# A change to a kernel

A Trainium2 kernel in raw Bass. Each change is traced through the code before it is run; then its result is given, and at the end why.

## The inputs

From the reference program:

~~~python
D_MODEL = 1024
BATCH = 1
SEQ = 1024
DEPTH = 1
MIX_WIDTH = D_MODEL
HEAD_DIM = 64
ATT_WIDTH = MIX_WIDTH // 2
ATT_HEADS = ATT_WIDTH // HEAD_DIM
IDX_HEADS = 4
IDX_DIM = HEAD_DIM
TOPK_MAX = 256
Q_BLOCK = 128
ROPE_THETA = 10000.0
INDEXER_SCALE = (IDX_HEADS ** -0.5) * (IDX_DIM ** -0.5)
SSD_WIDTH = MIX_WIDTH - ATT_WIDTH
SSD_HEAD_DIM = 64
SSD_HEADS = SSD_WIDTH // SSD_HEAD_DIM
SSD_GROUPS = 2
D_STATE = 64
CONV_WIDTH = 4
CONV_CH = SSD_WIDTH + 2 * SSD_GROUPS * D_STATE
CHUNK = 128
N_GROUPS_MOE = 4
EXPERTS_PER_GROUP = 4
N_EXPERTS = N_GROUPS_MOE * EXPERTS_PER_GROUP
TOP_K_IN_GROUP = 2
EXPERT_FF = 256
ALPHA = (2 * DEPTH) ** 0.25
BETA = (8 * DEPTH) ** -0.25
LN_EPS = 1e-5
IN_SPLIT_SIZES = (ATT_WIDTH, HEAD_DIM, HEAD_DIM, IDX_HEADS * IDX_DIM, IDX_DIM, IDX_HEADS, SSD_WIDTH, CONV_CH, SSD_HEADS)
IN_WIDTH = sum(IN_SPLIT_SIZES)
IN_SPLIT_POINTS = tuple(int(v) for v in np.cumsum(IN_SPLIT_SIZES)[:-1])
DEPTH_2 = 2
GRID_W = 64
NA_WIN_H = 8
NA_WIN_W = 16
def setup_inputs(seed=0):
    out = dict(first_inputs(seed))
    for name, value in second_inputs(seed + 1).items():
        if name != "x":
            out[name + "_2"] = value
    return out
def setup_inputs(seed=0):
    import zlib
    import numpy as np
    out = dict(_drawn_inputs(seed))
    spreads = {}
    factors = {'b_route_group': 5.802, 'b_route_expert': 5.144, 'swa_sink_2': 8.0, 'mla_q_norm_2': 2.681}
    for name, (base, spread) in spreads.items():
        noise = np.random.default_rng([zlib.crc32(name.encode()), seed]).standard_normal(out[name].shape)
        drawn = base * np.exp(spread * noise) if base else spread * noise
        out[name] = jnp.asarray(drawn.astype(out[name].dtype))
    for name, factor in factors.items():
        out[name] = (out[name] * factor).astype(out[name].dtype)
    return out
~~~

## The kernel

This version passes the check below. Parts that the changes do not touch are left out, as marked.

~~~python
from contextlib import ExitStack
import numpy as np
import concourse.bass as bass
from concourse import mybir
F32 = mybir.dt.float32
F32R = mybir.dt.float32r
U32 = mybir.dt.uint32
ALU = mybir.AluOpType
ACT = mybir.ActivationFunctionType
AX = mybir.AxisListType
P = 128
S = 1024
D = 1024
T = S // P
KD = D // P
HALF = 512
# ... lines 17 to 21 left out
TOPK = 256
# ... lines 23 to 25 left out
EXPERTS = 16
# ... lines 27 to 46 left out
CAP = 128
HIDE = -1e30
TAKEN = -3e38
BLOCKS = (2 * S - EXPERTS) // P + EXPERTS
class Book:
    def __init__(self, nc):
        self.nc = nc
        self.before = None
        self.count = 0
class Stage:
# ... lines 57 to 60 left out
    def __enter__(self):
        book = self.book
        nc = book.nc
        book.count += 1
        self.own = ExitStack()
        self.sems = [self.own.enter_context(nc.semaphore(f"{n}_{book.count}")) for n in self.names]
        self.opened = ExitStack()
        block = self.opened.enter_context(nc.Block(no_gpsimd_drain=False))
        old = book.before.sems if book.before else []
# ... lines 70 to 77 left out
    def __exit__(self, kind, value, trace):
# ... lines 79 to 85 left out
        if self.book.before:
            self.book.before.own.close()
        self.book.before = self
        return False
class Chain:
    def __init__(self, eng, sem):
        self.eng, self.sem, self.n = eng, sem, 0
    def step(self, ins):
        ins.then_inc(self.sem, 1)
        self.n += 1
        self.eng.wait_ge(self.sem, self.n)
def tile(t, size=P):
    return slice(t * size, (t + 1) * size)
def spread(ap, shape):
    return ap.unsqueeze(len(shape) - 1).broadcast_to(shape)
def turn(book, ps, ident, rows, turned, width, gain=None, meanwhile=()):
    nc = book.nc
    chunks = width // P
    groups = [(c, h) for c in range(chunks) for h in range(2)]
    with Stage(book, "turned_full", "read_by_act", "read_by_dve", meanwhile=meanwhile) as (block, full, by_act, by_dve):
        @block.tensor
        def _(pe):
            for g, (c, h) in enumerate(groups):
# ... lines 109 to 118 left out
        def _(act):
            for g, (c, h) in enumerate(groups):
# ... lines 121 to 128 left out
        def _(dve):
            for g, (c, h) in enumerate(groups):
# ... lines 131 to 138 left out
def root_mean_squares(book, rows, segments, eps, stats, junk, source=None, meanwhile=()):
# ... lines 140 to 143 left out
    with Stage(book, "rows_in0", "rows_in1", "rows_in2", "rows_in3", "squares", "means", "roots", "dve_steps",
# ... lines 145 to 152 left out
        def _(act):
            for t in range(T):
                if source is not None:
                    act.wait_ge(rows_in[t // 2], 16)
                for j, (a, b) in enumerate(segments):
                    if t * n + j >= 2:
                        act.wait_ge(squares, t * n + j - 1)
                    nc.scalar.activation(junk[:, (t * n + j) % 2, 0:b - a], rows[:, t, a:b], ACT.Square,
                                         accum_out=ss[:, t, j:j + 1]).then_inc(squares, 1)
# ... lines 162 to 165 left out
        def _(dve):
            chain = Chain(dve, steps)
            dve.wait_ge(squares, T * n)
            for j, (a, b) in enumerate(segments):
                ins = nc.vector.tensor_scalar(ss[:, :, j], ss[:, :, j], 1.0 / (b - a), eps, ALU.mult, ALU.add)
                if j == n - 1:
                    ins.then_inc(means, 1)
                else:
                    chain.step(ins)
            dve.wait_ge(roots, 1)
            chain.step(nc.vector.reciprocal(root, root))
            for t in range(T):
                for j, (a, b) in enumerate(segments):
                    nc.vector.tensor_scalar(rows[:, t, a:b], rows[:, t, a:b], root[:, t, j:j + 1], None, ALU.mult)
def layer_norm(book, rows, gain, shift, stats, after):
    nc = book.nc
    by_pool, by_dve = range(3), range(3, T)
    with ExitStack() as ctx, Stage(book, "moments", "roots", "dve_steps", "centred", "pool_gained",
# ... lines 184 to 186 left out
        bn = ctx.enter_context(nc.sbuf_tensor(f"bn{book.count}", [P, T, 2, 6], F32))
        mv = ctx.enter_context(nc.sbuf_tensor(f"mv{book.count}", [P, T, 2], F32))
# ... lines 189 to 191 left out
        def _(dve):
            chain = Chain(dve, steps)
            for t in range(T):
                for h in range(2):
                    ins = nc.vector.bn_stats(bn[:, t, h, :], rows[:, t, tile(h, HALF)])
            chain.step(ins)
            for t in range(T):
                ins = nc.vector.bn_aggr(mv[:, t, :], bn[:, t, :, :])
            chain.step(ins)
# ... lines 201 to 210 left out
            for n, t in enumerate(by_dve):
# ... lines 212 to 236 left out
def turn_split(book, ps, ident, rows, high, low, width, gain=None):
    nc = book.nc
    groups = [(c, h) for c in range(width // P) for h in range(2)]
    with Stage(book, "turned_full", "high_ready", "low_ready") as (block, full, high_ready, low_ready):
        @block.tensor
        def _(pe):
            for g, (c, h) in enumerate(groups):
# ... lines 244 to 249 left out
        def _(act):
            for g, (c, h) in enumerate(groups):
# ... lines 252 to 258 left out
        def _(dve):
            for g, (c, h) in enumerate(groups):
# ... lines 261 to 268 left out
def split_products(nc, out, pairs):
    terms = [t for lh, ll, rh, rl in pairs for t in ((lh, rh), (lh, rl), (ll, rh))]
    for n, (left, right) in enumerate(terms):
        last = nc.tensor.matmul(out, left, right, start=(n == 0), stop=(n == len(terms) - 1))
    return last
def rotate(book, ps, turner, cos, sin, raw, chunks, parts=P):
    nc = book.nc
    order, chunks = chunks, len(chunks)
    with ExitStack() as ctx, Stage(book, "turned_full", "cos_done", "sin_done", "rotated") as (
            block, full, cos_done, sin_done, rotated):
        by_cos = ctx.enter_context(nc.sbuf_tensor(f"by_cos{book.count}", [P, 2, S], F32))
        by_sin = ctx.enter_context(nc.sbuf_tensor(f"by_sin{book.count}", [P, 2, S], F32))
        @block.tensor
        def _(pe):
            for n in range(chunks):
                if n >= 4:
                    pe.wait_ge(sin_done, n - 3)
                for h in range(2):
                    last = nc.tensor.matmul(ps[0:parts, 2 * (n % 4) + h, :], turner[0:parts, 0:parts],
                                            raw[0:parts, order[n], tile(h, HALF)], start=True, stop=True)
                last.then_inc(full, 1)
        @block.gpsimd
        def _(pool):
            for n in range(chunks):
                if n >= 2:
                    pool.wait_ge(rotated, n - 1)
                nc.gpsimd.tensor_tensor(by_cos[0:parts, n % 2, :], raw[0:parts, order[n], :], cos[0:parts, :],
                                        ALU.mult).then_inc(cos_done, 1)
        @block.vector
        def _(dve):
            for n in range(chunks):
# ... lines 300 to 307 left out
                nc.vector.tensor_tensor(raw[0:parts, order[n], :], by_cos[0:parts, n % 2, :], by_sin[0:parts, n % 2, :],
                                        ALU.add).then_inc(rotated, 1)
def attend(book, ps, ident, items, scale, widest):
    nc = book.nc
    N = len(items)
    groups = [(n, j) for n, item in enumerate(items) for j in range((item["keys"] // P + 3) // 4)]
    count = [len([1 for m, _ in groups if m == n]) for n in range(N)]
    first = [sum(count[:n]) for n in range(N)]
    by_act = [items[n]["add"] is not None or g % 2 == 0 for g, (n, _) in enumerate(groups)]
    def copied(eng, act_copied, dve_copied, g):
        if by_act[g]:
            eng.wait_ge(act_copied, sum(by_act[:g + 1]))
        else:
            eng.wait_ge(dve_copied, g + 1 - sum(by_act[:g + 1]))
    with ExitStack() as ctx, Stage(
# ... lines 323 to 326 left out
        sb = lambda name, shape: ctx.enter_context(nc.sbuf_tensor(f"{name}{book.count}", shape, F32))
# ... lines 328 to 335 left out
        def raw(n, a=0, b=P):
            flat = ps[:, 2 * (n % 2):2 * (n % 2) + 2, :].rearrange("p a b -> p (a b)")
            return flat[a:b, 0:items[n]["keys"]]
        @block.tensor
        def _(pe):
            def score(n):
# ... lines 342 to 344 left out
                for a, b, q, k in item["scores"]:
                    for h in range((item["keys"] + BANK - 1) // BANK):
                        lo, hi = h * BANK, min((h + 1) * BANK, item["keys"])
# ... lines 348 to 350 left out
            score(0)
            score(1)
            for n, item in enumerate(items):
                pe.wait_ge(probs_ready, n + 1)
                chunks = item["keys"] // P
                for j in range(count[n]):
# ... lines 357 to 363 left out
                if n + 2 < N:
                    score(n + 2)
                if n >= 2:
                    pe.wait_ge(written, n - 1)
                for j in range(count[n]):
# ... lines 369 to 377 left out
        def _(act):
            def exponentials(n):
# ... lines 380 to 386 left out
                source = logits[:, n % 2, 0:item["keys"]] if item["add"] else raw(n)
                nc.scalar.activation(probs[:, n % 2, 0:item["keys"]], source, ACT.Exp, scale=scale,
                                     bias=less[:, s4], accum_out=total[:, s4]).then_inc(probs_ready, 1)
# ... lines 390 to 393 left out
            for n, item in enumerate(items):
                for j in range(count[n]):
                    g = first[n] + j
                    if by_act[g]:
# ... lines 398 to 400 left out
                        w = min(4, item["keys"] // P - 4 * j) * P
# ... lines 402 to 406 left out
        def _(dve):
            chain = Chain(dve, steps)
            def maxima(n):
# ... lines 410 to 416 left out
                if item["add"]:
                    for a, b, add in item["add"]:
                        ins = nc.vector.tensor_tensor_reduce(
                            logits[a:b, n % 2, 0:item["keys"]], raw(n, a, b), add, 1.0, -3e38, ALU.add, ALU.max,
                            m[a:b, :])
                        if b < P:
                            ins.then_inc(steps, 1)
                            chain.n += 1
                    chain.step(ins)
# ... lines 426 to 431 left out
            def write(n):
# ... lines 433 to 439 left out
                dve.wait_ge(values_used, first[n] + count[n])
# ... lines 441 to 444 left out
            for n, item in enumerate(items):
                for j in range(count[n]):
                    g = first[n] + j
                    if not by_act[g]:
# ... lines 449 to 451 left out
                        w = min(4, item["keys"] // P - 4 * j) * P
# ... lines 453 to 456 left out
def project_index(book, ps, A, xt, raw, small):
    nc = book.nc
    with ExitStack() as ctx, Stage(book, "x_in0", "x_in1", "w_in", "w_rows_in", "full", "read") as (
            block, x_in0, x_in1, w_in, w_rows_in, full, read):
        x_in = [x_in0, x_in1]
        wt = ctx.enter_context(nc.sbuf_tensor("wt_index", [P, len(INDEX_CHUNKS), KD, P], F32))
        wr = ctx.enter_context(nc.sbuf_tensor("wr_small", [P, KD, SMALL], F32))
# ... lines 464 to 480 left out
                    last.then_inc(full, 1)
                    g += 1
            pe.wait_ge(w_rows_in, 16)
            for t in range(T):
                if g >= 8:
                    pe.wait_ge(read, g - 7)
                for k in range(KD):
                    last = nc.tensor.matmul(ps[:, g % 8, 0:SMALL], xt[:, k, tile(t)], wr[:, k, :],
                                            start=(k == 0), stop=(k == KD - 1))
                last.then_inc(full, 1)
                g += 1
        @block.scalar
        def _(act):
            g = 0
            for h in range(2):
                for chunk in INDEX_CHUNKS:
                    act.wait_ge(full, g + 1)
                    nc.scalar.activation(raw[:, chunk, tile(h, HALF)], ps[:, g, :], ACT.Copy).then_inc(read, 1)
                    g += 1
            for t in range(T):
                act.wait_ge(full, g + 1)
                nc.scalar.activation(small[:, t, :], ps[:, g % 8, 0:SMALL], ACT.Copy).then_inc(read, 1)
# ... lines 503 to 525 stand in the diff
        w_in = [w_in0, w_in1, w_in2]
        sb = lambda name, shape: ctx.enter_context(nc.sbuf_tensor(name, shape, F32))
        wt = sb("wt", [P, M, KD, P])
        wz = wt[:, 0:4, :, :].rearrange("p m k c -> p (m k c)").rearrange("p (k w) -> p k w", w=ROWS_Z)
# ... lines 530 to 537 stand in the diff
            for n, (a, b) in enumerate(pieces):
                sp.dma_start(wt[:, a:b], A["w_turned"][:, a:b]).then_inc(w_in[n], 16)
            sp.wait_ge(projected, 8)
            sp.dma_start(wz, A["w_rows_z"]).then_inc(w_z_in, 16)
        @block.gpsimd
        def _(pool):
            nc.gpsimd.memset(xbc[:, :, 0:CONV - 1], 0.0).then_inc(edge_zero, 1)
        @block.tensor
        def _(pe):
            n = 0
            for what, i in order:
                if what == "project":
                    m, part = groups[i]
                    if i >= 4:
                        pe.wait_ge(kept, i - 3)
                    if m is None:
                        pe.wait_ge(w_z_in, 16)
                    else:
                        pe.wait_ge(w_in[piece_of[m]], 16)
                    for k in range(KD):
                        if m is None:
                            lhs, rhs = xt[:, k, tile(part)], wz[:, k, :]
# ... lines 560 to 563 left out
                    continue
                keys = (i + 1) * P
                for h in range(IDX_HEADS):
# ... lines 567 to 569 left out
                    for b in range((keys + BANK - 1) // BANK):
                        lo, hi = b * BANK, min((b + 1) * BANK, keys)
# ... lines 572 to 574 left out
                    n += 1
        @block.scalar
        def _(act):
            n = 0
            for what, i in order:
                if what == "project":
                    m, part = groups[i]
                    act.wait_ge(projected, i + 1)
                    out = z[:, part, :] if m is None else chunks[m][:, tile(part, HALF)]
                    nc.scalar.activation(out, ps[:, 4 + i % 4, :], ACT.Copy).then_inc(kept, 1)
                    continue
                keys = (i + 1) * P
                for h in range(IDX_HEADS):
                    act.wait_ge(full, n + 1)
                    if n >= 4:
                        act.wait_ge(scored, n - 3)
                    flat = ps[:, 2 * (n % 2):2 * (n % 2) + 2, :].rearrange("p a b -> p (a b)")
                    nc.scalar.activation(relu[:, n % 4, 0:keys], flat[:, 0:keys], ACT.Relu).then_inc(positive, 1)
                    n += 1
        @block.vector
        def _(dve):
            chain = Chain(dve, steps)
# ... lines 597 to 612 stand in the diff
                        ins = nc.vector.tensor_scalar(sc, relu[:, n % 4, 0:keys], iw[:, t, h:h + 1], None, ALU.mult)
                    else:
                        ins = nc.vector.scalar_tensor_tensor(out=sc, in0=relu[:, n % 4, 0:keys],
                                                             scalar=iw[:, t, h:h + 1], in1=sc, op0=ALU.mult,
                                                             op1=ALU.add)
                    ins.then_inc(scored, 1)
# ... lines 619 to 628 stand in the diff
            block, taps_in, steps, summed, done):
        taps = ctx.enter_context(nc.sbuf_tensor("taps", [P, XBC_CHUNKS, CONV], F32))
        bias = ctx.enter_context(nc.sbuf_tensor("conv_bias", [P, XBC_CHUNKS], F32))
        acc = ctx.enter_context(nc.sbuf_tensor("conv_acc", [P, 2, S], F32))
        @block.sync
        def _(sp):
            sp.dma_start(taps[:, :, :], A["conv_w"]).then_inc(taps_in, 16)
            sp.dma_start(bias[:, :], A["conv_b"]).then_inc(taps_in, 16)
        @block.vector
        def _(dve):
            chain = Chain(dve, steps)
            dve.wait_ge(taps_in, 32)
            for m in range(XBC_CHUNKS):
                if m >= 2:
                    dve.wait_ge(done, m - 1)
                a = acc[:, m % 2, :]
                chain.step(nc.vector.tensor_scalar(a, xbc[:, m, 0:S], taps[:, m, 0:1], None, ALU.mult))
                for j in range(1, CONV):
                    ins = nc.vector.scalar_tensor_tensor(out=a, in0=xbc[:, m, j:j + S], scalar=taps[:, m, j:j + 1],
                                                         in1=a, op0=ALU.mult, op1=ALU.add)
                    if j < CONV - 1:
                        chain.step(ins)
                ins.then_inc(summed, 1)
        @block.scalar
        def _(act):
            act.wait_ge(taps_in, 32)
            for m in range(XBC_CHUNKS):
                act.wait_ge(summed, m + 1)
                nc.scalar.activation(mixed[:, m, :], acc[:, m % 2, :], ACT.Silu,
                                     bias=bias[:, m:m + 1]).then_inc(done, 1)
def state_space(book, ps, A, ident, ones, mixed, small, z, ssd):
# ... lines 660 to 662 left out
    with ExitStack() as ctx:
        sb = lambda name, shape: ctx.enter_context(nc.sbuf_tensor(name, shape, F32))
# ... lines 665 to 683 left out
        with Stage(book, "consts_in", "full", "read", "exp_a", "exp_x", "one_more", "logged", "dt_ready",
# ... lines 685 to 730 left out
            def _(dve):
# ... lines 732 to 742 left out
                chain.step(nc.vector.tensor_scalar(cum[:, :, :], u2[:, :, :], 0.0, None, ALU.is_equal))
# ... lines 744 to 760 left out
        with Stage(book, "a_upto_ready", "spans_full", "spans_ready", "pairs_full", "pairs_ready", "x_ready",
# ... lines 762 to 766 left out
            sb = lambda name, shape: inner.enter_context(nc.sbuf_tensor(name, shape, F32))
# ... lines 768 to 822 left out
            def _(act):
                for c in range(T):
# ... lines 825 to 827 left out
                    for h in range(H):
                        ins = nc.scalar.activation(spans[:, h, :], ps[:, h // 4, tile(h % 4)], ACT.Exp,
                                                   bias=less_cum[:, c, h:h + 1])
                    ins.then_inc(spans_ready, 1)
# ... lines 832 to 852 left out
            def _(dve):
# ... lines 854 to 856 left out
                for c in range(T):
# ... lines 858 to 882 left out
                    if c >= 1:
                        for g in range(2):
                            part = slice(g * 256, (g + 1) * 256)
                            ins = nc.vector.tensor_tensor(heads(yo[:, part]), heads(ps[:, 5 + 2 * g, 0:256]),
                                                          spread(grown[:, c, g * G:(g + 1) * G], [P, G, HD]),
                                                          ALU.mult)
                        chain.step(ins)
# ... lines 890 to 893 left out
        with Stage(book, "gates", "gated", "squares", "means", "roots", "dve_steps") as (
                block, gates, gated, squares, means, roots, steps), ExitStack() as inner:
            junk = inner.enter_context(nc.sbuf_tensor("junk2_ssd", [P, HALF], F32))
            @block.scalar
            def _(act):
                for c in range(T):
                    nc.scalar.activation(z[:, c, :], z[:, c, :], ACT.Silu).then_inc(gates, 1)
                for c in range(T):
                    act.wait_ge(gated, c + 1)
                    nc.scalar.activation(junk[:, :], ssd[:, c, :], ACT.Square,
                                         accum_out=ss[:, c:c + 1]).then_inc(squares, 1)
# ... lines 905 to 921 left out
def mix_out(book, ps, weights, high, low, residual_scale, rows, source, after=None):
    nc = book.nc
    units = [(h, slice(4 * q, 4 * q + 4)) for h in range(2) for q in range(2)]
    with ExitStack() as ctx, Stage(book, "w_in0", "w_in1", "w_in2", "w_in3", "rows_in", "high_ready", "low_ready",
# ... lines 926 to 928 left out
        w = ctx.enter_context(nc.sbuf_tensor(f"w_mix{book.count}", [P, 2, 4, HALF], F32))
        w_high = ctx.enter_context(nc.sbuf_tensor(f"w_high{book.count}", [P, KD, D], F32R))
        w_low = ctx.enter_context(nc.sbuf_tensor(f"w_low{book.count}", [P, KD, D], F32R))
        @block.sync
        def _(sp):
            for u, (h, ks) in enumerate(units):
# ... lines 935 to 944 left out
        def _(act):
            for u, (h, ks) in enumerate(units):
# ... lines 947 to 961 left out
        def _(dve):
            for u, (h, ks) in enumerate(units):
# ... lines 964 to 976 left out
def route_one(book, ps, A, turned, picked, weights):
    nc = book.nc
    GR, PER = 4, 4
    W = GR + EXPERTS
    with ExitStack() as ctx, Stage(book, "w_in", "bias_in", "full", "shifted", "exps", "dve_steps") as (
            block, w_in, bias_in, full, shifted, exps, steps):
        sb = lambda name, shape: ctx.enter_context(nc.sbuf_tensor(name, shape, F32))
# ... lines 984 to 1017 left out
        def _(dve):
            chain = Chain(dve, steps)
            def first_of(out, values, top):
                chain.step(nc.vector.tensor_tensor(out[:, :, :], values, spread(top, [P, T, 4]), ALU.is_equal))
# ... lines 1022 to 1027 left out
            for t in range(T):
                dve.wait_ge(full, t + 1)
                ins = nc.vector.tensor_tensor(logit[:, t, :], ps[:, t, 0:W], bias[:, :], ALU.add)
            chain.step(ins)
            groups = logit[:, :, 0:GR]
            chain.step(nc.vector.tensor_reduce(m[:, :], groups, AX.X, ALU.max))
            nc.vector.tensor_tensor(b[:, :, :], groups, spread(m[:, :], [P, T, GR]), ALU.subtract).then_inc(shifted, 1)
            first_of(onehot, groups, m[:, :])
# ... lines 1036 to 1047 left out
            chain.step(nc.vector.scalar_tensor_tensor(out=tmp[:, :, :], in0=pick[:, :, :], scalar=HIDE,
# ... lines 1049 to 1057 left out
            for n, of_four in enumerate((pick, both)):
# ... lines 1059 to 1061 left out
def place_tokens(book, ps, A, picked, ones, slots, block_tokens, block_expert):
    nc = book.nc
    E = EXPERTS
    with ExitStack() as ctx, Stage(book, "consts_in", "counted_ready", "sums_full", "onehots_ready", "tokens_full",
                                   "dve_steps") as (block, consts_in, counted_ready, sums_full, onehots_ready,
                                                    tokens_full, steps):
        sb = lambda name, shape: ctx.enter_context(nc.sbuf_tensor(name, shape, F32))
        upto = sb("upto_p", [P, P])
        count = sb("count", [P, P])
# ... lines 1071 to 1073 left out
        before = sb("before", [P, T, E])
# ... lines 1075 to 1083 left out
        at = sb("at", [P, 2 * T])
# ... lines 1085 to 1095 left out
        def _(sp):
            for to, what in ((upto, A["upto"]), (count, A["count"]), (eights, A["eights"]), (token, A["token"])):
# ... lines 1098 to 1112 left out
        def _(dve):
# ... lines 1114 to 1121 left out
            chain.step(nc.vector.memset(before[:, 0, :], 0.0))
            for t in range(1, T):
                chain.step(tt(before[:, t, :], before[:, t - 1, :], totals[:, t - 1, :], ALU.add))
            chain.step(tt(n_e[:, :], before[:, T - 1, :], totals[:, T - 1, :], ALU.add))
            chain.step(tt(pos[:, :, :], inclusive, both[:, :, :], ALU.subtract))
            chain.step(tt(pos[:, :, :], pos[:, :, :], before[:, :, :], ALU.add))
            chain.step(tt(over[:, :, :], spread(n_e[:, :], [P, E, 8]), eights[:, :].unsqueeze(1).broadcast_to([P, E, 8]),
                          ALU.is_gt))
# ... lines 1130 to 1134 left out
            chain.step(tt(past[:, :, :], spread(count[:, 0:BLOCKS], [P, BLOCKS, E]),
                          ends[:, :].unsqueeze(1).broadcast_to([P, BLOCKS, E]), ALU.is_ge))
            chain.step(nc.vector.tensor_reduce(expert[:, :], past[:, :, :], AX.X, ALU.add))
            chain.step(ts(block_expert[:, :], expert[:, :], float(E - 1), None, ALU.min))
            for n in range(2):
                chain.step(tt(prod[:, n, :, :], picked[:, n, :, :], pos[:, :, :], ALU.mult))
            chain.step(nc.vector.tensor_reduce(at[:, :], flat2(prod[:, :, :, :]), AX.X, ALU.add))
# ... lines 1142 to 1145 left out
            chain.step(tt(ge[:, :, :], spread(at[:, :], [P, 2 * T, 7]),
                          eights[:, 1:8].unsqueeze(1).broadcast_to([P, 2 * T, 7]), ALU.is_ge))
            chain.step(nc.vector.tensor_reduce(q[:, :], ge[:, :, :], AX.X, ALU.add))
            chain.step(nc.vector.scalar_tensor_tensor(out=within[:, :], in0=q[:, :], scalar=-float(P), in1=at[:, :],
                                                      op0=ALU.mult, op1=ALU.add))
            chain.step(tt(blk[:, :], start[:, :], q[:, :], ALU.add))
            chain.step(nc.vector.scalar_tensor_tensor(out=slot[:, :], in0=blk[:, :], scalar=float(P),
                                                      in1=within[:, :], op0=ALU.mult, op1=ALU.add))
            nc.vector.tensor_copy(slots.rearrange("p a b -> p (a b)"), slot[:, :])
            chain.step(tt(hot_slot[:, :, :], count[:, :].unsqueeze(1).broadcast_to([P, 2 * T, P]),
                          spread(within[:, :], [P, 2 * T, P]), ALU.is_equal))
            chain.step(tt(hot_block[:, :, :], count[:, 0:BLOCKS].unsqueeze(1).broadcast_to([P, 2 * T, BLOCKS]),
                          spread(blk[:, :], [P, 2 * T, BLOCKS]), ALU.is_equal))
            for n in range(2):
                ins = tt(hot_block[:, n * T:(n + 1) * T, :], hot_block[:, n * T:(n + 1) * T, :],
                         spread(token[:, :], [P, T, BLOCKS]), ALU.mult)
                if n == 0:
                    chain.step(ins)
            ins.then_inc(onehots_ready, 1)
            dve.wait_ge(tokens_full, 1)
            nc.vector.tensor_copy(block_tokens[:, :], ps[:, 2, 0:BLOCKS])
def experts_one(book, ps, A, ident, block_tokens, block_expert):
# ... lines 1168 to 1170 left out
    with ExitStack() as ctx:
        sb = lambda name, shape, dt=F32: ctx.enter_context(nc.sbuf_tensor(name, shape, dt))
# ... lines 1173 to 1180 left out
        take_from = sb("take_from_1", [P, 1], U32)
        unit_sems = [f"unit{n}_in" for n in range(UNITS)]
        with Stage(book, *unit_sems, "x_turned", "x_read", "silu_done", "hid_ready", "hid_turned",
# ... lines 1184 to 1212 left out
            def _(pool):
                def gather(b, ready):
                    nc.gpsimd.tensor_copy(take_from[:, :], block_tokens[:, bass.ds(b, 1)]).then_inc(ready, 1)
                    pool.wait_ge(ready, 1)
                    pool.wait_ge(ready, 1 if isinstance(b, int) else b)
# ... lines 1218 to 1295 left out
def combine_one(book, A, slots, weights, rows):
    nc = book.nc
    with ExitStack() as ctx, Stage(book, "scaled", "added") as (block, scaled, added):
        part = ctx.enter_context(nc.sbuf_tensor("part", [P, 4, D], F32))
# ... lines 1300 to 1320 left out
def project_two(book, ps, A, layer, high, low, qk, rows_out):
    nc = book.nc
    TURNED, UNITS = 5, 8
    W = 2 * P
    with ExitStack() as ctx, Stage(book, "w_in", "high_ready", "low_ready", "full", "read") as (
            block, w_in, high_ready, low_ready, full, read):
        w = ctx.enter_context(nc.sbuf_tensor("w_unit", [P, KD * W], F32))
        w_high = ctx.enter_context(nc.sbuf_tensor("w_unit_high", [P, 2, KD * W], F32R))
        w_low = ctx.enter_context(nc.sbuf_tensor("w_unit_low", [P, 2, KD * W], F32R))
        mine = bass.ds(layer * P, P)
        groups = [(u, m, h) for u in range(TURNED) for m in range(2) for h in range(2)]
        groups += [(u, None, t) for u in range(TURNED, UNITS) for t in range(T)]
# ... lines 1333 to 1349 left out
        def _(pe):
            for g, (u, m, part) in enumerate(groups):
# ... lines 1352 to 1364 left out
        def _(act):
# ... lines 1366 to 1369 left out
            for g, (u, m, part) in enumerate(groups):
                if (g == 0 or groups[g - 1][0] != u) and u + 1 < UNITS:
# ... lines 1372 to 1379 left out
        def _(dve):
            for u in range(UNITS):
                if u >= 2:
                    dve.wait_ge(full, len([g for g in groups if g[0] <= u - 2]))
# ... lines 1384 to 1386 left out
def expand_latents(book, ps, A, layer, latents, k_rope, q, k, v):
    nc = book.nc
    H = MLA_HEADS
    with ExitStack() as ctx, Stage(book, "w_in", "full", "read", "shared") as (block, w_in, full, read, shared):
        wq = ctx.enter_context(nc.sbuf_tensor("w_uq", [P, 2, H * MLA_D], F32))
        wkv = ctx.enter_context(nc.sbuf_tensor("w_ukv", [P, 2 * H * HD], F32))
# ... lines 1393 to 1443 left out
def choose_tokens(book, ps, A, layer, ident, turned, gates, index, units):
    nc = book.nc
    rounds = CAP // 8
    with ExitStack() as ctx, Stage(book, "w_in", "full", "shifted", "exps", "aff_ready", "aff_turned", "dve_steps",
                                   "chosen", "slots_full", "units_in") as (
            block, w_in, full, shifted, exps, aff_ready, aff_turned, steps, chosen, slots_full, units_in):
        sb = lambda name, shape, dt=F32: ctx.enter_context(nc.sbuf_tensor(name, shape, dt))
# ... lines 1451 to 1455 left out
        best = sb("best_aff", [EXPERTS, CAP])
        where = sb("where", [EXPERTS, CAP], U32)
# ... lines 1458 to 1465 left out
        def _(pe):
# ... lines 1467 to 1477 left out
            nc.tensor.transpose(ps[:, 2, 0:EXPERTS], best[:, :], ident[0:EXPERTS, 0:EXPERTS])
# ... lines 1479 to 1484 left out
        def _(dve):
# ... lines 1486 to 1498 left out
            for r in range(rounds):
                top = best[:, 8 * r:8 * r + 8]
                chain.step(nc.vector.max(top, byexp[:, :]))
                nc.vector.max_index(where[:, 8 * r:8 * r + 8], top, byexp[:, :])
                chain.step(nc.vector.match_replace(byexp[:, :], top, byexp[:, :], -1.0))
# ... lines 1504 to 1517 left out
def unit_rows(ring, n):
    return ring[:, n % ring.shape[1], :].rearrange("p (k f) -> p k f", k=4 if n < UP_UNITS else 2)
def experts_two(book, ps, A, layer, taken_in, summed, ident, gain, gates, index, raw, rows_dram, sum_dram):
    nc = book.nc
    UP, RING, AHEAD = UP_UNITS, 6, 4
    with ExitStack() as ctx:
        sb = lambda name, shape, dt=F32: ctx.enter_context(nc.sbuf_tensor(name, shape, dt))
# ... lines 1525 to 1534 left out
        take_from = sb("take_from", [P, 1], U32)
        add_to = sb("add_to", [P, 1], U32)
# ... lines 1537 to 1539 left out
        with Stage(book, *unit_sems, "high_ready", "low_ready", "unit_used", "x_turned", "x_high_ready",
# ... lines 1541 to 1556 left out
            def _(pool):
                def gather(e, ready):
                    nc.gpsimd.tensor_copy(take_from[:, :], index[:, bass.ds(e, 1)]).then_inc(ready, 1)
                    pool.wait_ge(ready, 1)
                    pool.wait_ge(ready, 1 if isinstance(e, int) else e)
# ... lines 1562 to 1636 left out
            def _(act):
# ... lines 1638 to 1643 left out
                def high_x(e):
                    for h in range(2):
                        act.wait_ge(x_turned, 2 * e + h + 1)
                        for j in range(4):
                            c = 4 * h + j
                            ins = nc.scalar.activation(x_high[:, c, :], ps[:, h, tile(j)], ACT.Copy,
                                                       scale=gain[:, c:c + 1])
                        ins.then_inc(x_high_ready, 1)
# ... lines 1652 to 1681 left out
            def _(dve):
# ... lines 1683 to 1686 left out
                def low_x(e):
                    for h in range(2):
                        dve.wait_ge(x_high_ready, 2 * e + h + 1)
                        for j in range(4):
                            c = 4 * h + j
                            ins = nc.vector.scalar_tensor_tensor(out=x_low[:, c, :], in0=ps[:, h, tile(j)],
# ... lines 1693 to 1695 left out
                        ins.then_inc(x_low_ready, 1)
# ... lines 1697 to 1744 left out
def neighbourhood_items(qk, v, v_shifted, bias, out):
    items = []
    for t in range(T):
        for h in range(NA_HEADS):
            half = slice((h % 2) * HD, (h % 2 + 1) * HD)
            scores, add, values = [], [], []
            for j in range(2):
# ... lines 1752 to 1756 left out
                scores.append((a, b, q, k))
                dr = start - r + NA_H - 1
                add.append((a, b, bias[a:b, h, dr * GRID_W:(dr + NA_H) * GRID_W]))
                rows, first = (v, start // 2) if start % 2 == 0 else (v_shifted, (start - 1) // 2)
                values.append((a, b, [rows[:, first + c, h * HD:(h + 1) * HD] for c in range(4)]))
            items.append(dict(scores=scores, keys=NA_H * GRID_W, add=add, values=values,
                              out=out[:, t, h * HD:(h + 1) * HD], sink=None))
    return items
def sparse_items(raw, small, masks, moff, out):
    items = []
    for t in range(T):
        keys = (t + 1) * P
        for h in range(HEADS):
            half = slice((h % 2) * HD, (h % 2 + 1) * HD)
            items.append(dict(
                scores=[(0, P, raw[half, h // 2, tile(t)], raw[half, 6, 0:keys])], keys=keys,
                add=[(0, P, masks[:, moff[t]:moff[t] + keys])],
# ... lines 1774 to 1776 left out
def latent_items(q, k, v, out):
    return [dict(scores=[(0, P, q[0:MLA_D, h, tile(t)], k[0:MLA_D, h, :])], keys=S, add=None,
# ... lines 1779 to 1781 left out
def window_items(qk, v, band, sink, out):
    items = []
    for t in range(T):
        lo, hi = max(t - 1, 0), min(t + 1, T - 1)
        keys = (hi - lo + 1) * P
        at = (lo - t + 1) * P
        for h in range(SWA_HEADS):
            half = slice((h % 2) * HD, (h % 2 + 1) * HD)
            kv = h // (SWA_HEADS // 2)
            items.append(dict(
                scores=[(0, P, qk[half, 4 + h // 2, tile(t)], qk[half, 7 + kv, lo * P:(hi + 1) * P])], keys=keys,
                add=[(0, P, band[:, at:at + keys])],
# ... lines 1794 to 1796 left out
def block_one(book, ps, A, ident, ones, stats):
    nc = book.nc
    moff = [P * t * (t + 1) // 2 for t in range(T)]
    sb = lambda ctx, name, shape: ctx.enter_context(nc.sbuf_tensor(name, shape, F32))
    with ExitStack() as mid:
        heads_out = sb(mid, "heads_out", [P, T, D])
        ssd = heads_out[:, :, HALF:D]
        with ExitStack() as choice:
            raw = sb(choice, "raw", [P, ROPE_CHUNKS, S])
            small = sb(choice, "small", [P, T, SMALL])
            masks = sb(choice, "masks", [P, moff[T - 1] + S])
            with ExitStack() as early:
                xbc = sb(early, "xbc", [P, XBC_CHUNKS, S + CONV - 1])
                z = heads_out[:, :, 0:HALF]
                def rotate_chunks(chunks):
                    with ExitStack() as part:
                        turner = sb(part, f"turner_{book.count}", [P, P])
                        cos = sb(part, f"cos_{book.count}", [P, S])
                        sin = sb(part, f"sin_{book.count}", [P, S])
                        load(book, [(turner[:, :], A["turner64"]), (cos[:, :], A["cos64"]), (sin[:, :], A["sin64"])])
                        rotate(book, ps, turner, cos, sin, raw, chunks)
                with ExitStack() as projection:
# ... lines 1819 to 1821 left out
                    choose_keys(book, ps, A, xt, raw, small, xbc, z, masks, moff)
# ... lines 1823 to 1826 left out
            attend(book, ps, ident, sparse_items(raw, small, masks, moff, heads_out), HD ** -0.5, S)
        rows = heads_out
        with ExitStack() as part:
            high = part.enter_context(nc.sbuf_tensor("mix_high", [P, KD, S], F32R))
            low = part.enter_context(nc.sbuf_tensor("mix_low", [P, KD, S], F32R))
# ... lines 1832 to 1841 left out
        slots = mid.enter_context(nc.sbuf_tensor("slots", [P, 2, T], U32))
        block_tokens = mid.enter_context(nc.sbuf_tensor("block_tokens", [P, BLOCKS], U32))
        block_expert = mid.enter_context(nc.sbuf_tensor("block_expert", [P, BLOCKS], U32))
# ... lines 1845 to 1858 left out
def block_two(book, ps, A, ident, stats):
    nc = book.nc
    sb = lambda ctx, name, shape, dt=F32: ctx.enter_context(nc.sbuf_tensor(name, shape, dt))
# ... lines 1862 to 1869 left out
def layer_two(book, ps, A, layer, taken_in, summed, ident, stats, sb):
    nc = book.nc
    with ExitStack() as whole:
# ... lines 1873 to 1875 left out
        index = sb(whole, "slot_index", [P, EXPERTS], U32)
# ... lines 1877 to 1985 left out
def program(nc, A):
    with ExitStack() as ctx:
        ps = ctx.enter_context(nc.psum_tensor("ps", [P, 8, BANK], F32))
        ident = ctx.enter_context(nc.sbuf_tensor("ident", [P, P], F32))
        ones = ctx.enter_context(nc.sbuf_tensor("ones", [P, P], F32))
        stats = ctx.enter_context(nc.sbuf_tensor("stats", [P, 2, 3 * T], F32))
# ... lines 1992 to 2106 left out
~~~

## The check

Each version is built for the chip and then run in the instruction-level simulator with its race detector on. The run must end, and the outputs must be finite and agree with the reference within bounds. A version can fail by a data race, a semaphore race, a deadlock, NaN or inf, wrong values, a read of memory that it has not written, or a refusal by the build. The simulator fills memory that was never written with NaN and refuses most reads of bytes that still belong to an earlier tile.

## Change 1, to the kernel above

~~~diff
--- before.py
+++ after.py
@@ -503,23 +503,21 @@
                 g += 1
 def choose_keys(book, ps, A, xt, raw, small, xbc, z, masks, moff):
     nc = book.nc
-    rounds = TOPK // 8
     chunks = [raw[:, c, :] for c in OTHER_CHUNKS] + [xbc[:, c, CONV - 1:] for c in range(XBC_CHUNKS)]
     M = len(chunks)
     pieces = [(0, 3), (3, 7), (7, M)]
     piece_of = [n for n, (a, b) in enumerate(pieces) for _ in range(a, b)]
     groups = [(m, h) for m in range(M) for h in range(2)] + [(None, t) for t in range(T)]
-    before = {2: 0, 3: 0}
-    for t in range(4, T):
-        before[t] = len(groups) * sum(range(3, t)) // sum(range(3, T + 1))
     order = []
     done = 0
     for t in range(2, T):
-        while done < before[t]:
+        order.append(("scores", t))
+        if t >= 3:
             order.append(("project", done))
             done += 1
-        order.append(("scores", t))
     order += [("project", g) for g in range(done, len(groups))]
+    tiles = range(2, T)
+    NT = len(tiles)
     with ExitStack() as ctx, Stage(book, "causal_in", "w_in0", "w_in1", "w_in2", "w_z_in", "edge_zero", "projected",
                                    "kept", "full", "positive", "scored", "dve_steps") as (
             block, causal_in, w_in0, w_in1, w_in2, w_z_in, edge_zero, projected, kept, full, positive, scored, steps):
@@ -530,8 +528,12 @@
         causal = sb("causal", [P, P])
         iw = sb("iw", [P, T, IDX_HEADS])
         relu = sb("relu", [P, 4, S])
-        score = sb("score", [P, S])
-        best = sb("best", [P, 8])
+        sign = sb("sign", [P, NT])
+        less_wanted = sb("less_wanted", [P, NT])
+        found = sb("found", [P, NT])
+        edge = ctx.enter_context(nc.sbuf_tensor("edge", [P, NT], U32))
+        refused = ctx.enter_context(nc.sbuf_tensor("refused", [P, NT], U32))
+        bound = sb("bound", [P, NT])
         @block.sync
         def _(sp):
             sp.dma_start(causal[:, :], A["causal"]).then_inc(causal_in, 16)
@@ -597,16 +599,15 @@
             chain.step(nc.vector.tensor_scalar(iw[:, :, :], small[:, :, IW0:IW0 + IDX_HEADS], INDEXER_SCALE, None,
                                                ALU.mult))
             dve.wait_ge(causal_in, 16)
+            for t in range(2):
+                mask = masks[:, moff[t]:moff[t] + (t + 1) * P]
+                if t:
+                    nc.vector.memset(mask[:, 0:t * P], 0.0)
+                nc.vector.tensor_copy(mask[:, t * P:], causal[:, :])
+            score = [masks[:, moff[t]:moff[t] + (t + 1) * P] for t in tiles]
             n = 0
-            for t in range(T):
+            for sc, t in zip(score, tiles):
                 keys = (t + 1) * P
-                mask = masks[:, moff[t]:moff[t] + keys]
-                if t < 2:
-                    if t:
-                        nc.vector.memset(mask[:, 0:t * P], 0.0)
-                    nc.vector.tensor_copy(mask[:, t * P:keys], causal[:, :])
-                    continue
-                sc = score[:, 0:keys]
                 for h in range(IDX_HEADS):
                     dve.wait_ge(positive, n + 1)
                     if h == 0:
@@ -619,10 +620,53 @@
                     n += 1
                     dve.wait_ge(scored, n)
                 chain.step(nc.vector.tensor_tensor(sc[:, t * P:keys], sc[:, t * P:keys], causal[:, :], ALU.add))
-                for _ in range(rounds):
-                    chain.step(nc.vector.max(best[:, :], sc))
-                    chain.step(nc.vector.match_replace(sc, best[:, :], sc, TAKEN))
-                chain.step(nc.vector.tensor_scalar(mask, sc, TAKEN / 2, HIDE, ALU.is_ge, ALU.mult))
+            def col(ap, n):
+                return ap[:, n:n + 1]
+            flags = relu[:, :, :].rearrange("p a b -> p (a b)").bitcast(mybir.dt.bfloat16)
+            def count(op, edges, start):
+                for n, sc in enumerate(score):
+                    at = moff[tiles[n]] - moff[2]
+                    ins = nc.vector.tensor_scalar(flags[:, at:at + sc.shape[1]], sc,
+                                                  edges if isinstance(edges, float) else col(edges, n),
+                                                  start if isinstance(start, float) else col(start, n), op, ALU.add,
+                                                  accum_out=col(found, n))
+                chain.step(ins)
+            count(ALU.is_ge, 0.0, -float(TOPK))
+            chain.step(nc.vector.tensor_scalar(sign[:, :], found[:, :], 0.0, None, ALU.is_ge))
+            for n, t in enumerate(tiles):
+                width = (t + 1) * P
+                ins = nc.vector.tensor_scalar(col(less_wanted, n), col(sign, n), float(width - 2 * TOPK + 1),
+                                              -float(width - TOPK + 1), ALU.mult, ALU.add)
+            chain.step(ins)
+            chain.step(nc.vector.tensor_scalar(sign[:, :], sign[:, :], 2.0, -1.0, ALU.mult, ALU.add))
+            for n, sc in enumerate(score):
+                ins = nc.vector.tensor_scalar(sc, sc, col(sign, n), None, ALU.mult)
+            nc.vector.memset(edge[:, :].bitcast(F32), 2.0)
+            chain.step(ins)
+            for b in range(30, -1, -1):
+                count(ALU.is_ge, edge[:, :].bitcast(F32), less_wanted)
+                chain.step(nc.vector.tensor_scalar(refused[:, :], found[:, :], 0.0, float(1 << b), ALU.is_lt,
+                                                   ALU.mult))
+                if b:
+                    chain.step(nc.vector.scalar_tensor_tensor(out=edge[:, :], in0=refused[:, :], scalar=1 << (b - 1),
+                                                              in1=edge[:, :], op0=ALU.bitwise_xor,
+                                                              op1=ALU.bitwise_xor))
+                else:
+                    chain.step(nc.vector.tensor_tensor(edge[:, :], edge[:, :], refused[:, :], ALU.bitwise_xor))
+            chain.step(nc.vector.tensor_tensor(bound[:, :], edge[:, :].bitcast(F32), sign[:, :], ALU.mult))
+            for n, sc in enumerate(score):
+                width = sc.shape[1]
+                above, equal, place = (relu[:, j, 0:width] for j in range(3))
+                chain.step(nc.vector.tensor_scalar(sc, sc, col(sign, n), None, ALU.mult))
+                nc.vector.tensor_scalar(equal, sc, col(bound, n), None, ALU.is_equal)
+                chain.step(nc.vector.tensor_scalar(above, sc, col(bound, n), -float(TOPK), ALU.is_gt, ALU.add,
+                                                   accum_out=col(found, n)))
+                chain.step(nc.vector.tensor_scalar(col(found, n), col(found, n), -1.0, None, ALU.mult))
+                chain.step(nc.vector.tensor_tensor_scan(place, equal, equal, 0.0, ALU.add, ALU.max))
+                chain.step(nc.vector.scalar_tensor_tensor(out=equal, in0=place, scalar=col(found, n), in1=equal,
+                                                          op0=ALU.is_le, op1=ALU.mult))
+                chain.step(nc.vector.tensor_tensor(above, above, equal, ALU.add))
+                chain.step(nc.vector.tensor_scalar(sc, above, 0.0, HIDE, ALU.is_equal, ALU.mult))
 def convolve(book, A, xbc, mixed):
     nc = book.nc
     with ExitStack() as ctx, Stage(book, "taps_in", "dve_steps", "summed", "done") as (
~~~

### Trace

1. The hunks, in order.
- Hunk 1 drops `rounds` and the `before` table. `order` now places one ("project", done) after each ("scores", t) with t >= 3. It adds `tiles = range(2, T)` and `NT` = 6.
- Hunk 2 drops `score` [P, S] and `best`. It adds `sign`, `less_wanted`, `found`, `bound` (F32 [P, 6]) and `edge`, `refused` (U32 [P, 6]).
- Hunk 3 moves the t = 0, 1 masks ahead of the loop and makes `score` a list of views into `masks`.
- Hunk 4 replaces the 32 max/match_replace rounds by a sign choice, a bitwise search over 31 bits in `edge`, and a pass that rebuilds the mask with ties. It reuses `relu` as scratch. The only semaphore is `steps`, through `chain`.

2. Order and deadlock. `order` runs scores 2, scores 3, project 0, scores 4, project 1, scores 5, project 2, scores 6, project 3, scores 7, project 4, then the rest. PE and ACT walk the same list. Project 4 on PE waits `kept` >= 1, which ACT gives after project 0, earlier in its list. ACT's relu waits `scored` >= n - 3, which DVE gives per head with no dependence on projection. DVE has 6 * 4 = 24 scores to consume, n = 0..23, and ACT makes 24. The `wz` load still waits `projected` >= 8, after groups 0..7, which read chunks 0..3. No cycle shows in the printed lines; the PE waits for scoring are left out.

3. Does the score list fit in `masks`? `moff[2]` = 384 and `moff[7]` = 3584, and 3584 + 1024 = 4608, the declared width. Views do not overlap: tile 2 covers 384..767 and tile 3 starts at 768. Each is written at h == 0 before it is read at h = 1, with `dve.wait_ge(scored, n)` between. The t = 1 memset covers 128 columns and the copy covers the next 128, disjoint.

4. Scratch in `relu`. `flags` has 4 * 1024 * 2 = 8192 bf16 columns. Tile 7 starts at 3584 - 384 = 3200 and ends at 4224, inside. Could ACT still be writing `relu`? DVE has passed `positive` >= 24, the last relu write, before any count. Closed by `dve.wait_ge(positive, n + 1)`. SBUF use falls: 4 KiB of `score` goes and six 24-byte tensors come.

5. The counting form. `tensor_scalar(..., op, ALU.add, accum_out=...)` is used as if op1 were the reduction and scalar2 its start. The Trainium skill does not say how scalar2 acts with an accumulator, so this stays an open risk. Two pointer scalars must share a dtype: `edge` is bitcast to F32 and `less_wanted` is F32, so this holds. Sums are integers of at most 1024, exact in the F32 `found`.

6. Rank arithmetic. With sign 1, `less_wanted` = (width - 511) - (width - 255) = -256. With sign 0 it is -(width - 255), the rank of the same element once values are negated. For t = 2 that is 129, and a row has at most 127 causal-hidden entries, so the threshold is a real score. Correct for both signs.

7. Bit search. 2.0 is 0x40000000, bit 30. At b = 30, `refused` is 0 or 2^30, and `edge` becomes edge ^ refused ^ 2^29. At b = 15 it clears bit 15 if refused and sets bit 14. At b = 0 only `refused` is folded in. Hidden magnitudes near 1e30 never number enough to carry the edge toward an infinity pattern. The 31 trips end at the largest pattern with enough elements at or above it.

8. Final pass. `place` = max(equal + state, equal) is a running count of ties. `found` negated is 256 minus the number above. `equal` keeps the first such ties, and `sc` becomes 0 for chosen and HIDE for others. Reads of `above`, `equal`, `place` and `found` each follow a `chain.step`; `equal` has no increment, but the `above` instruction behind it does, and its wait precedes the scan.

9. The same question for each instruction left outside the chain: which one has its result read before a later increment covers it? In `count` only the last of six carries the step, which covers the five before it on DVE's strict FIFO. The negation block is different. The six `ins = nc.vector.tensor_scalar(sc, sc, col(sign, n), ...)` are issued, then `nc.vector.memset(edge[:, :].bitcast(F32), 2.0)`, then `chain.step(ins)`. The name `ins` still holds the sixth tensor_scalar, because the memset's result is not assigned.

10. Follow that into the stream. With steps at k before: sixth tensor_scalar, inc steps to k + 1 on completion; memset of `edge`, no inc; wait steps >= k + 1; then the first count of b = 30, reading `edge[:, 0:1]` as a pointer scalar. The wait is met by an instruction ahead of the memset, so it says nothing about the memset. No DVE datapath instruction stands between the memset and that reader.

11. Does engine order close it? The skill's VectorE page states that the DRAIN does not make a same-engine read-after-write safe, and that a per-partition [P, 1] scalar operand used by the very next instruction was read stale in every trial. A semaphore or an intervening instruction removes that; here there is neither. `edge` has no earlier write, so the value read could be unwritten memory. Nothing orders the write with the read, whichever way the simulator times it.

12. Other places after this. The `edge` update in the b loop, `refused`, `bound` and `sign` all have their own steps. The integer immediate `1 << (b - 1)` with bitwise ops on U32 fits raw-bit mode, where an immediate is a raw pattern. No second fault appears.

13. Weighing. The certain finding is the `edge` memset whose completion no wait covers before the first count of the search. It is met at b = 30, column 0, on every schedule. The accumulator form and builder checks are only uncertain. The forecast is a data race on `edge`, between the memset and the tensor_scalar that reads it.

Verdict before the run: it fails with a data race (chance of passing: 9 in 100).

### Result

The version failed with a data race.

~~~text
RaceCondition: Single-core race (core 0)
READ(edge) without proper synchronization with prior op WRITE(edge) which is DVE instruction #61, but this READ is only synchronized with DVE instructions through #60.
Prior Instruction I-949 : DVE Memset out=[dt.float32@edge_set:[[6, 128], [1, 6]]] mode=Const constant=1073741824 
Current Instruction I-951 : DVE TensorScalarPtr wait:S[dve_steps_5]>=12 out=[dt.bfloat16@relu_set:[[8192, 128], [1, 384]], dt.float32@found_set:[[6, 128], [1, 1]]] in=[dt.float32@masks_set+384:[[4608, 128], [1, 384]], dt.float32@edge_set:[[6, 128], [1, 1]], dt.float32@less_wanted_set:[[6, 128], [1, 1]]] op0=AluOpType.is_ge reverse0=False op1=AluOpType.add reverse1=False apply_transpose=False is_tensor_scalar_addr=False is_scalar_tensor_tensor=False is_tensor_tensor_scan=False negate_second_output=False 
~~~

## Trying a fix

Steps 9 to 11 found this: I-949, DVE instruction #61, is the unstepped `edge` memset; I-951's `dve_steps_5` >= 12 reaches only #60, the sixth sign multiply. The step can sit on the memset, the later of the two. No other printed place shares the slip.

~~~diff
--- before.py
+++ after.py
@@ -642,6 +642,5 @@
             for n, sc in enumerate(score):
                 ins = nc.vector.tensor_scalar(sc, sc, col(sign, n), None, ALU.mult)
-            nc.vector.memset(edge[:, :].bitcast(F32), 2.0)
-            chain.step(ins)
+            chain.step(nc.vector.memset(edge[:, :].bitcast(F32), 2.0))
             for b in range(30, -1, -1):
                 count(ALU.is_ge, edge[:, :].bitcast(F32), less_wanted)
~~~

The same wait, still for 12, now counts the completion of instruction #61. The six multiplies stand ahead of it on VectorE's in-order queue, so they are covered too, and no count or space changes. What remains is whatever the race hid: `scalar2` as the start of the accumulation, the integer immediate of the two xors, and the tie scan. Their arithmetic traces correctly, so a pass is likely. Chance of passing: 84 in 100.

The patched version passed the check.

The run confirms the step on the memset and, in the simulator, the arithmetic that the forecast held open; the patched version was not run on a chip. The patch cures the fault: the first count now starts only after `edge` is written. It adds no wait and takes back no part of the change. The printed lines show no further place to mend.

## Why change 1 failed

The rule that decides is that a same-engine read-after-write on VectorE needs, between the two, a wait on a completion that covers the writer or an explicit drain. The Trainium skill's VectorE page agrees that the DRAIN does not make such a read safe. Before the change each `max`, `match_replace` and mask write of the selection carried its own step, and there was no `edge` to fill.

A chip is likely exposed too (inferred, not run): that page measured a [P, 1] scalar operand, written by a `tensor_reduce` directly before its reader with no semaphore between them, read stale in every trial. The writer here is a memset, the wait between it and the reader does not cover it, and no DVE datapath instruction stands between them.

The trace in hindsight. Steps 9 to 11 decided it, and they hold. Step 10's k is 11: one step for `iw`, six for the causal adds, and one each for the first count, `sign`, `less_wanted` and the second `sign`.

Step 5's doubt about scalar2 with an accumulator is settled for the build and simulator by the patched version, which keeps that form; the chip was not run. The same pass answers step 12's integer immediate there. Step 2 rested partly on left-out PE waits; the patched version keeps that order and finished. The trace named no second fault, and the run showed none.

To carry over. When an unassigned instruction is placed between a loop that sets `ins` and `chain.step(ins)`, check which instruction carries the increment, and whether anything reads what the later one wrote before a wait that covers it.
